# A change to a kernel

A Trainium2 kernel in Tile for eight cores. Each change is traced through the code before it is run; then its result is given, and at the end why.

## The inputs

From the reference program:

~~~python
D_MODEL = 1024
BATCH = 1
SEQ = 1024
DEPTH = 1
CTX_LEN = 256
GRID_W = 64
HG_DK = 128
HG_DV = 128
HG_HEADS = (D_MODEL // 2) // HG_DV
ML_DK = 128
ML_DV = 128
ML_HEADS = (D_MODEL // 2) // ML_DV
HG_KW = HG_HEADS * HG_DK
HG_VW = HG_HEADS * HG_DV
ML_KW = ML_HEADS * ML_DK
ML_VW = ML_HEADS * ML_DV
MIX_WIDTH = HG_VW + ML_VW
HG_CHUNK = 32
ML_CHUNK = 64
CONV_K = 3
N_EXPERTS = 16
EC_CAPACITY = 2
EXPERT_FF = 1024
NORM_EPS = 1e-6
HG_Q = 0
HG_I = HG_Q + HG_KW
HG_G = HG_I + HG_VW
HG_FF = HG_G + HG_VW
ML_Q = HG_FF + 2 * HG_KW
ML_V = ML_Q + 2 * ML_KW
ML_O = ML_V + ML_VW
ML_GATES = ML_O + ML_VW
PROJ_OUT = ML_GATES + 4 * ML_HEADS
kernel_name = "hgrn2_mlstm_ec_moe_diffusion_block"
_drawn_inputs = setup_float32
def setup_float32(seed: int = 0) -> dict:
    key = jax.random.key(0)
    ks = jax.random.split(key, 24)
    f32 = jnp.float32
    nrm = lambda k, shape, s: s * jax.random.normal(k, shape, f32)
    D = D_MODEL
    gate_base = jnp.stack([jnp.zeros((ML_HEADS,), f32), jnp.linspace(3.0, 6.0, ML_HEADS, dtype=f32)])
    ml_gate_b = (jnp.broadcast_to(gate_base, (DEPTH, 2, 2, ML_HEADS)) + nrm(ks[10], (DEPTH, 2, 2, ML_HEADS), 0.1)).reshape(DEPTH, 4 * ML_HEADS)
    return {
        "x": nrm(ks[0], (BATCH, SEQ, D), 1.0),
        "c": nrm(ks[1], (BATCH, D), 1.0),
        "ctx": nrm(ks[2], (BATCH, CTX_LEN, D), 1.0),
        "c_ctx": nrm(ks[3], (D,), 1.0),
        "ada_w": nrm(ks[4], (DEPTH, D, 6 * D), 0.5 * D ** -0.5),
        "ada_b": nrm(ks[5], (DEPTH, 6 * D), 0.02),
        "norm1_w": 1.0 + nrm(ks[6], (DEPTH, D), 0.02),
        "w_in": nrm(ks[7], (DEPTH, D, PROJ_OUT), D ** -0.5),
        "conv_w": nrm(ks[8], (DEPTH, CONV_K, CONV_K, 2 * ML_KW), 1.0 / CONV_K),
        "conv_b": nrm(ks[9], (DEPTH, 2 * ML_KW), 0.02),
        "hg_lb_logits": nrm(ks[11], (DEPTH + 1, 2, HG_KW), 0.5),
        "ml_gate_b": ml_gate_b,
        "hg_norm_w": 1.0 + nrm(ks[12], (DEPTH, HG_VW), 0.02),
        "ml_norm_w": 1.0 + nrm(ks[13], (DEPTH, ML_VW), 0.02),
        "w_out": nrm(ks[14], (DEPTH, MIX_WIDTH, D), MIX_WIDTH ** -0.5),
        "norm2_w": 1.0 + nrm(ks[15], (DEPTH, D), 0.02),
        "router_w": nrm(ks[16], (DEPTH, D, N_EXPERTS), D ** -0.5),
        "exp_w_gate": nrm(ks[17], (DEPTH, N_EXPERTS, D, EXPERT_FF), D ** -0.5),
        "exp_w_up": nrm(ks[18], (DEPTH, N_EXPERTS, D, EXPERT_FF), D ** -0.5),
        "exp_w_down": nrm(ks[19], (DEPTH, N_EXPERTS, EXPERT_FF, D), EXPERT_FF ** -0.5),
        "final_norm_w": 1.0 + nrm(ks[20], (D,), 0.02),
    }
def setup_float32(seed=0):
    import zlib
    import numpy as np
    out = dict(_drawn_inputs(seed))
    spreads = {}
    factors = {'ctx': 4.72,
     'c_ctx': 4.098,
     'ada_b': 3.038,
     'norm1_w': 8.0,
     'conv_b': 64.0,
     'hg_lb_logits': 8.0,
     'hg_norm_w': 8.0,
     'ml_norm_w': 64.0,
     'norm2_w': 8.0,
     'final_norm_w': 8.555,
     'conv_w': 3.255}
    for name, (base, spread) in spreads.items():
        noise = np.random.default_rng([zlib.crc32(name.encode()), seed]).standard_normal(out[name].shape)
        drawn = base * np.exp(spread * noise) if base else spread * noise
        out[name] = __import__('jax').numpy.asarray(drawn.astype(out[name].dtype))
    for name, factor in factors.items():
        out[name] = (out[name] * factor).astype(out[name].dtype)
    return out
def setup_inputs():
    return {k: jnp.asarray(v).astype(jnp.bfloat16) for k, v in setup_float32(0).items()}
~~~

## The kernel

This version passes the check below. Parts that the changes do not touch are left out, as marked.

~~~python
import math
import concourse.bass as bass
from concourse import mybir
from concourse.kernels.custom_comms.mesh import (
    tile_mesh_allgather_device,
    tile_mesh_alltoall_device,
)
G = [list(range(8))]
AF = mybir.ActivationFunctionType
ALU = mybir.AluOpType
BF = mybir.dt.bfloat16
F32 = mybir.dt.float32
I32 = mybir.dt.int32
U16 = mybir.dt.uint16
HF = mybir.dt.float16
AX = mybir.AxisListType
LN_S = math.log(128.0 ** -0.5 * 0.25)
EPS = 1e-6
def input_shard_spec():
    e = (None, ("core_a", "core_b", "hbm"), None, None)
    return {"exp_w_gate": e, "exp_w_up": e, "exp_w_down": e}
def dbg(nc, name, ap):
    pass
def kernel(tc, ins, outs):
    nc = tc.nc
    V, S, T, P, Y = nc.vector, nc.scalar, nc.tensor, nc.gpsimd, nc.sync
    pid = nc.partition_id()
    head = pid // 2
    dirn = pid % 2
    with (
# ... lines 31 to 35 left out
    ):
        def ps(name, shape=(128, 512), dt=F32):
            return psp.tile(list(shape), dt, name=name, tag="ps")
        def psl(name, shape=(128, 512), dt=F32):
            return plp.tile(list(shape), dt, name=name, tag="pl")
        def ld(out, in_):
            tc.keep_in_program_order(Y.dma_start(out=out, in_=in_))
        def pin(i_):
            tc.keep_in_program_order(i_)
        est = tc.sbuf_pool(name="s1", bufs=1)
# ... lines 46 to 48 left out
        ifr = cst.tile([128, 128], F32, name="ifr")
        jfr = cst.tile([128, 128], F32, name="jfr")
        iint = s1.tile([128, 128], I32, name="iint")
        jint = s1.tile([128, 128], I32, name="jint")
# ... lines 53 to 56 left out
        idf = cst.tile([128, 128], F32, name="idf")
        V.tensor_tensor(out=idf[:], in0=ifr[:], in1=jfr[:], op=ALU.is_equal)
        ij = cst.tile([128, 2, 128], BF, name="ij")
        V.tensor_copy(ij[:, 0, :], idf[:])
        idb = ij[:, 0, :]
        revb = ij[:, 1, :]
        idhc = cst.tile([128, 128], HF, name="idhc")
        idh = idhc[:]
        tmpc = s1.tile([128, 128], F32, name="tmpc")
        V.tensor_tensor(out=tmpc[:], in0=ifr[:], in1=jfr[:], op=ALU.add)
        V.tensor_scalar(out=revb, in0=tmpc[:], scalar1=127.0, scalar2=None, op0=ALU.is_equal)
        perm = s1.tile([128, 128], BF, name="perm")
        V.tensor_copy(perm[:], ij[:, bass.ds(dirn, 1), :].rearrange("p o n -> p (o n)"))
        neg = cst.tile([128, 8], F32, name="neg")
        V.memset(neg[:], -0.5)
        vT = cst.tile([128, 128], F32, name="vT")
        m1g = cst.tile([128, 8, 4], F32, name="m1g")
        scb = cst.tile([128, 8, 2], HF, name="scb")
        def start_modulation():
            vps = ps("vps", (128, 16), BF)
            T.transpose(vps[:], rowsA[:], idb[0:16, 0:16])
            cth = cst.tile([128, 16], F32, name="cth")
# ... lines 79 to 88 left out
        rowsA = cst.tile([16, 128], BF, name="rowsA")
        rowsB = cst.tile([58, 128], BF, name="rowsB")
        rowsC = cst.tile([36, 128], BF, name="rowsC")
        ld(out=rowsA[0:8, :], in_=ins["c"][0, :].rearrange("(r p) -> r p", p=128))
        ld(out=rowsA[8:16, :], in_=ins["c_ctx"][:].rearrange("(r p) -> r p", p=128))
        ada1 = s1.tile([128, 8, 256], BF, name="ada1")
# ... lines 95 to 99 left out
        xs = sx.tile([128, 10, 1024], BF, name="xs", offset=0)
        def load_block(s):
            if s < 2:
                blk = dirn * (1 - 2 * s) + s
                src = ins["ctx"][0, bass.ds(blk * 128, 128), :]
            else:
                c = s - 2
                blk = dirn * (7 - 2 * c) + c
                src = ins["x"][0, bass.ds(blk * 128, 128), :]
            ld(out=xs[:, s, :], in_=src)
# ... lines 110 to 117 left out
        m1s = cst.tile([128, 4], F32, name="m1s")
        gate1 = cst.tile([128, 4], F32, name="gate1")
# ... lines 120 to 123 left out
        wt = sa.tile([128, 8, 912], BF, name="wt")
        win = ins["w_in"][0].rearrange("(k p) n -> p k n", p=128)
        CQ, CF, CMQ, CMK, CI, CMV, CG, CGO = 0, 128, 256, 384, 512, 640, 768, 784
# ... lines 127 to 142 left out
        gbias = s1.tile([128, 16], BF, name="gbias")
        ld(out=gbias[:], in_=ins["ml_gate_b"][0, :].partition_broadcast(128))
        ada2 = sa.tile([128, 8, 512], BF, name="ada2")
        ld(out=ada2[:], in_=ins["ada_w"][0, :, bass.ds(pid * 512 + 2048, 512)].rearrange("(k p) n -> p k n", p=128))
        m2s = cst.tile([128, 4], F32, name="m2s")
# ... lines 148 to 151 left out
        acol = cst.tile([128, 2, 8], F32, name="acol")
        bcol = cst.tile([128, 2, 8], F32, name="bcol")
# ... lines 154 to 157 left out
        ss = s1.tile([128, 10], F32, name="ss")
        kT = sa.tile([128, 9, 128], HF, name="kT")
        sb = sa.tile([128, 8, 128], BF, name="sb")
        junk = kT[:].bitcast(BF).rearrange("p s n -> p (s n)")[:, 0:1024]
        junk2 = sb[:].rearrange("p s n -> p (s n)")
        rstd = s1.tile([128, 10], F32, name="rstd")
        pm = sa.tile([128, 10, 128], HF, name="pm")
# ... lines 165 to 176 left out
        u = sa.tile([128, 8, 1280], HF, name="u")
# ... lines 178 to 194 left out
        tri = s1.tile([128, 128], F32, name="tri")
        V.tensor_tensor(out=tri[:], in0=ifr[:], in1=jfr[:], op=ALU.is_ge)
        onesf = cst.tile([128, 128], F32, name="onesf")
        V.memset(onesf[:], 1.0)
        onesb = s1.tile([128, 512], BF, name="onesb")
        V.memset(onesb[:], 1.0)
        bigm = s1.tile([128, 128], BF, name="bigm")
        V.tensor_scalar(out=bigm[:], in0=tri[:], scalar1=-1e30, scalar2=1e30, op0=ALU.mult, op1=ALU.add)
        xint = s1.tile([128, 128], I32, name="xint")
        V.tensor_tensor(out=xint[:], in0=iint[:], in1=jint[:], op=ALU.bitwise_xor)
        xm = s1.tile([128, 128], F32, name="xm")
        V.tensor_copy(xm[:], xint[:])
        V.tensor_tensor(out=xm[:], in0=xm[:], in1=tri[:], op=ALU.mult)
        masks = {}
        mk_ = s1.tile([128, 128], U16, name="mask0")
        V.tensor_copy(mk_[:], idf[:])
        masks[0] = mk_
        for b in (1, 2, 4, 8):
            m = s1.tile([128, 128], U16, name=f"mask{b}")
            tm = s1.tile([128, 128], F32, name=f"tmask{b}", tag="tmask")
# ... lines 215 to 217 left out
        m = s1.tile([128, 128], U16, name="mask16")
        V.tensor_scalar(out=m[:], in0=xm[:], scalar1=16.0, scalar2=None, op0=ALU.is_ge)
        masks[16] = m
        onesw = cst.tile([128, 2, 128], BF, name="onesw")
        V.memset(onesw[:, 0, :], 1.0)
        V.memset(onesw[:, 1, :], 0.5)
        sel3 = cst.tile([96, 16], BF, name="sel3")
        for i in range(3):
            V.tensor_copy(sel3[32 * i:32 * i + 32, :], idb[32 * i:32 * i + 32, 32 * i:32 * i + 16])
        slc = cst.tile([128, 2], F32, name="slc")
        V.tensor_scalar(out=slc[:, 0:1], in0=jfr[:, 0:1], scalar1=-192.0, scalar2=None, op0=ALU.add)
        V.tensor_scalar(out=slc[:, 1:2], in0=jfr[:, 0:1], scalar1=-191.5, scalar2=None, op0=ALU.add)
        order_pe = [True]
        def mm(out, lhsT, rhs, start=True, stop=True):
            i_ = T.matmul(out, lhsT=lhsT, rhs=rhs, start=start, stop=stop)
            if order_pe[0]:
                pin(i_)
        def tr(out, in_, ident):
            i_ = T.transpose(out, in_, ident)
            if order_pe[0]:
                pin(i_)
        def warm(n):
            wp = ps("warm")
            for _ in range(n):
                mm(wp[:], lhsT=onesw[:, 0, :], rhs=g2b[:, 0:512])
        def proj(col, t0, t1, name):
            p_ = ps(name)
            for k in range(8):
                mm(p_[:, 0:t1 - t0], lhsT=wt[:, k, col:col + 128], rhs=u[:, k, t0:t1], start=(k == 0), stop=(k == 7))
            return p_
        lbc = cst.tile([128, 4], F32, name="lbc")
        V.tensor_tensor(out=lbc[:, 0:1], in0=vT[:, 56:57], in1=vT[:, 57:58], op=ALU.subtract)
        S.activation(lbc[:, 1:2], lbc[:, 0:1], AF.Tanh, scale=0.5)
        c2 = cst.tile([128, 4], F32, name="c2")
        V.tensor_scalar(out=c2[:, 0:1], in0=lbc[:, 1:2], scalar1=-0.25, scalar2=0.25, op0=ALU.mult, op1=ALU.add)
        V.tensor_scalar(out=c2[:, 1:2], in0=c2[:, 0:1], scalar1=-1.0, scalar2=None, op0=ALU.mult)
        V.tensor_scalar(out=c2[:, 2:3], in0=c2[:, 0:1], scalar1=-1.0, scalar2=1.0, op0=ALU.mult, op1=ALU.add)
        V.tensor_scalar(out=c2[:, 3:4], in0=c2[:, 0:1], scalar1=0.5, scalar2=None, op0=ALU.mult)
        ff = s1.tile([128, 1280], F32, name="ff")
        kt = s1.tile([128, 1280], HF, name="kt")
        for (t0, t1) in ((0, 256), (256, 768), (768, 1280)):
            zp = proj(CF, t0, t1, "zp")
            tf = scr.tile([128, 512], F32, name="tf", tag="scr")[:, 0:t1 - t0]
# ... lines 261 to 263 left out
        q2 = s1.tile([128, 1024], HF, name="q2")
        qt = s1.tile([128, 1024], HF, name="qt")
        for hf in range(2):
# ... lines 267 to 269 left out
            tq = scr.tile([128, 512], F32, name="tq", tag="scr")
# ... lines 271 to 273 left out
        ssb = s1.tile([128, 8, 128], BF, name="ssb")
        V.memset(ssb[:], 0.0)
        tots = {1: ff}
        for b in (1, 2, 4, 8, 16, 32, 64):
            tots[2 * b] = s1.tile([128, 1280 // (2 * b)], F32, name=f"tot{2 * b}")
        def evac_scores(sp, hf, b):
            V.copy_predicated(ssb[:, 4 * hf:4 * hf + 4, :], masks[b][:].unsqueeze(1).to_broadcast([128, 4, 128]),
                              sp[:].rearrange("p (c n) -> p c n", c=4))
        def decay_tree():
            sps = []
            for hf in range(2):
# ... lines 285 to 328 left out
        m2g = cst.tile([128, 8, 4], F32, name="m2g")
        fnw = cst.tile([128, 128], BF, name="fnw")
        rw = cst.tile([128, 8, 16], BF, name="rw")
        wo = wts.tile([128, 8, 1024], BF, name="wo", offset=32768)
        xo = wtb.tile([128, 1024], BF, name="xo")
        wg = wts.tile([128, 2, 8, 1024], BF, name="wg", offset=0)
        wu0 = wtb.tile([128, 8, 1024], BF, name="wu0")
# ... lines 336 to 341 left out
        gate2 = cst.tile([128, 4], F32, name="gate2")
# ... lines 343 to 351 left out
        cws = s1.tile([128, 20], F32, name="cws")
        cwt = s1.tile([128, 2, 2, 9], F32, name="cwt")
        cd = sx.tile([128, 20, 128], BF, name="cd", offset=0)
# ... lines 355 to 363 left out
        pads = [sx.tile([128, 18, 66], HF, name=f"pad{a}", offset=5120 + a * 2400) for a in range(2)]
        cpad = sx.tile([128, 258], HF, name="cpad", offset=9920)
        hv = s1.tile([128, 10, 128], HF, name="hv")
        mv = s1.tile([128, 10, 129], HF, name="mv")
        V.memset(mv[:, :, 128:129], 1.0)
        gts = s1.tile([128, 10, 16], F32, name="gts")
        sndA = s1.tile([128, 8, 128], BF, name="sndA")
        sndB = s1.tile([128, 8, 256], BF, name="sndB")
        def slot_of(c):
            return dirn * (7 - 2 * c) + c
        def token_major(s):
            n = 272 if s < 2 else 400
            vp = ps("vp")
            for k in range(8):
                mm(vp[:, 0:n], lhsT=u[:, k, s * 128:s * 128 + 128], rhs=wt[:, k, CI:CI + n], start=(k == 0), stop=(k == 7))
            S.activation(hv[:, s, :], vp[:, 0:128], AF.Copy)
            S.activation(mv[:, s, 0:128], vp[:, 128:256], AF.Copy)
            S.activation(gts[:, s, :], vp[:, 256:272], AF.Copy)
            if s >= 2:
                S.activation(sndB[:, bass.ds(slot_of(s - 2), 1), 128:256].rearrange("p o n -> p (o n)"), vp[:, 272:400], AF.Copy)
        def conv_proj(a, hf):
            kp = ps("kp")
            for k in range(8):
                mm(kp[:], lhsT=wt[:, k, (CMQ, CMK)[a]:(CMQ, CMK)[a] + 128], rhs=u[:, k, 256 + 512 * hf:768 + 512 * hf],
                   start=(k == 0), stop=(k == 7))
                if k == 3:
                    yield
            S.activation(pads[a][:, 1 + 8 * hf:9 + 8 * hf, 1:65], kp[:].rearrange("p (r c) -> p r c", c=64), AF.Copy)
            yield
# ... lines 393 to 405 left out
        gi = s1.tile([128, 10], F32, name="gi")
        gf = s1.tile([128, 10], F32, name="gf")
        gcl = dirn * 8 + head
        V.tensor_tensor(out=gts[:], in0=gts[:], in1=gbias[:].unsqueeze(1).to_broadcast([128, 10, 16]), op=ALU.add)
        V.tensor_copy(gi[:], gts[:, :, bass.ds(gcl, 1)].rearrange("p s o -> p (s o)"))
        V.tensor_copy(gf[:], gts[:, :, bass.ds(gcl + 4, 1)].rearrange("p s o -> p (s o)"))
        ga = s1.tile([128, 10], F32, name="ga")
# ... lines 413 to 415 left out
        lf = s1.tile([128, 10], F32, name="lf")
        V.scalar_tensor_tensor(out=lf[:], in0=gf[:], scalar=0.0, in1=ga[:], op0=ALU.min, op1=ALU.subtract)
        ce = s1.tile([128, 11], F32, name="ce")
        V.memset(ce[:, 0:1], 0.0)
        V.tensor_tensor_scan(out=ce[:, 1:11], data0=onesf[:, 0:10], data1=lf[:], initial=0.0, op0=ALU.mult, op1=ALU.add)
        bcum = s1.tile([128, 10], F32, name="bcum")
        gg = s1.tile([128, 10], F32, name="gg")
        gsc = s1.tile([128, 10], F32, name="gsc")
        gT = s1.tile([10, 128], F32, name="gT")
        lm = s1.tile([10, 128], F32, name="lm")
        cr = s1.tile([1, 11], F32, name="cr")
        crs = s1.tile([1, 10], F32, name="crs")
        cc = s1.tile([10, 1], F32, name="cc")
        mend = s1.tile([128, 11], F32, name="mend")
        mrow = s1.tile([10, 128], F32, name="mrow")
# ... lines 431 to 433 left out
        em = s1.tile([128, 10], F32, name="em")
        wk = s1.tile([128, 10], F32, name="wk")
        ws = s1.tile([128, 10], F32, name="ws")
        wi = s1.tile([10, 128], BF, name="wi")
        pex = pm[:].bitcast(BF).rearrange("p s n -> p (s n)")[:, 0:1024]
        def gates():
            gps = ps("gps")
            bp, gtp, crp, mcp = gps[:, 0:10], gps[0:10, 128:256], gps[0:1, 16:26], gps[:, 64:74]
# ... lines 442 to 490 left out
        cfs = [s1.tile([128, 129], F32, name=f"cf{i}") for i in range(4)]
        sfs = [t_[:, 0:128] for t_ in cfs]
        rB = wtb.tile([128, 8, 256], BF, name="rB")
        def hg_states():
            ktp = psl("ktp", (128, 1024), HF)
            ktq = psl("ktq", (128, 1024), HF)
# ... lines 497 to 529 left out
        mq = s1.tile([128, 1024], HF, name="mq")
        mk = s1.tile([128, 1280], HF, name="mk")
        mqk = [mq, mk]
        tc_ = sx.tile([128, 256], F32, name="tcv", offset=10496)
        tcs = [sx.tile([128, 512], F32, name=f"tcx{i}", offset=11520 + 2048 * i) for i in range(2)]
        def ctx_proj():
            kp = proj(CMK, 0, 256, "kp")
            S.activation(cpad[:, 1:257], kp[:, 0:256], AF.Copy)
        def ctx_conv():
            yc = ps("yc")
            for j in range(3):
                mm(yc[:, 0:256], lhsT=cd[:, 9 + 3 + j, :], rhs=cpad[:, j:j + 256], start=(j == 0), stop=False)
            mm(yc[:, 0:256], lhsT=cd[:, 19, :], rhs=onesb[:, 0:256], start=False, stop=True)
            S.activation(tc_[:, 0:256], yc[:, 0:256], AF.Tanh, scale=0.5)
            V.scalar_tensor_tensor(out=mk[:, 0:256], in0=tc_[:, 0:256], scalar=1.0, in1=yc[:, 0:256], op0=ALU.add, op1=ALU.mult)
        def conv(a, hf):
            yp = ps("yp")
            yv = yp[:].rearrange("p (r c) -> p r c", c=64)
# ... lines 548 to 557 left out
        mkT = sx.tile([128, 9, 128], BF, name="mkT", offset=15616)
        cb = sx.tile([128, 8, 129], BF, name="cb", offset=17920)
        def ml_states():
            mts = []
            for s in range(9):
# ... lines 563 to 608 left out
        mod2 = cst.tile([128, 32], F32, name="mod2")
        V.tensor_tensor(out=mod2[:], in0=m2g[:].rearrange("p r f -> p (r f)"), in1=vT[:, 24:56], op=ALU.add)
        a2c = cst.tile([128, 8], F32, name="a2c")
        V.scalar_tensor_tensor(out=a2c[:], in0=mod2[:, 16:24], scalar=1.0, in1=vT[:, 58:66], op0=ALU.add, op1=ALU.mult)
        b2c = mod2[:, 8:16]
        modb = cst.tile([128, 32], BF, name="modb")
        V.tensor_copy(modb[:], mod2[:])
        g1b = s1.tile([128, 1024], BF, name="g1b")
        g2b = wtb.tile([128, 1024], BF, name="g2b")
        for (dst, base) in ((g1b, 0), (g2b, 24)):
# ... lines 619 to 624 left out
        nw = cst.tile([128, 8], F32, name="nw")
        V.tensor_scalar(out=nw[:, 0:4], in0=vT[:, 66:70], scalar1=0.5 * math.sqrt(128.0), scalar2=None, op0=ALU.mult)
        V.tensor_scalar(out=nw[:, 4:8], in0=vT[:, 70:74], scalar1=0.5, scalar2=None, op0=ALU.mult)
        woh = wo[:].bitcast(HF)
        for k in range(8):
            P.tensor_tensor(out=woh[:, k, :], in0=wo[:, k, :], in1=g1b[:], op=ALU.mult)
        rwa = cst.tile([128, 8, 16], HF, name="rwa")
# ... lines 632 to 636 left out
        rbias = cst.tile([128, 16], F32, name="rbias")
# ... lines 638 to 658 left out
        xps = [psl(f"xp{hf}") for hf in range(2)]
        for hf in range(2):
            mm(xps[hf][:], lhsT=idb, rhs=xo[:, 512 * hf:512 * hf + 512], start=True, stop=False)
        gA4 = ff[:, 0:512].rearrange("p (h n) -> p h n", h=4)
        gB = xo[:].bitcast(F32)
        sth = s1.tile([128, 4], F32, name="sth")
        denp = ps("denp", (128, 8))
        nums = []
        for hf in range(2):
            wbp = ps("wbp")
            scp = ps("scp")
            for c in range(4 * hf, 4 * hf + 4):
                o0 = (c % 4) * 128
                s = c + 2
                mm(wbp[:, o0:o0 + 128], lhsT=idb[0:10, s:s + 1].to_broadcast([10, 128]), rhs=wi[:])
                mm(scp[:, o0:o0 + 128], lhsT=mk[:, s * 128:s * 128 + 128], rhs=mq[:, c * 128:c * 128 + 128])
            V.tensor_tensor(out=wq[:, 512 * hf:512 * hf + 512], in0=mq[:, 512 * hf:512 * hf + 512], in1=wbp[:], op=ALU.mult)
            V.tensor_tensor(out=pt[:, 512 * hf:512 * hf + 512], in0=pex[:, 512 * hf:512 * hf + 512], in1=scp[:], op=ALU.mult)
        op2 = ps("op2")
        mm(op2[:].rearrange("p (h n) -> p h n", h=4), lhsT=revb, rhs=rB[:, 1::2, 128:256], start=True, stop=True)
        hgp = ps("hgp")
        h3 = hgp[:].rearrange("p (h n) -> p h n", h=4)
        mm(h3, lhsT=idb, rhs=rB[:, 0::2, 0:128], start=True, stop=False)
        mm(h3, lhsT=revb, rhs=rB[:, 1::2, 0:128], start=False, stop=True)
        for h in range(4):
            S.activation(ff[:, 512 + h * 128:640 + h * 128], h3[:, h, :], AF.Square, accum_out=sth[:, h:h + 1])
        P.tensor_scalar(out=sth[:], in0=sth[:], scalar1=128 * EPS, scalar2=None, op0=ALU.add)
        P.tensor_tensor(out=sth[:], in0=sth[:], in1=neg[:, 0:4], op=ALU.pow)
        g_in = rB[:, 0::2, 128:256]
        S.activation(gA4, g_in, AF.Tanh, scale=0.5)
        V.scalar_tensor_tensor(out=gA4, in0=gA4, scalar=1.0, in1=g_in, op0=ALU.add, op1=ALU.mult)
        S.activation(gB, op2[:], AF.Tanh, scale=0.5)
        V.tensor_scalar(out=gB, in0=gB, scalar1=1.0, scalar2=None, op0=ALU.add)
        for h in range(4):
            V.scalar_tensor_tensor(out=q2[:, h * 128:h * 128 + 128], in0=h3[:, h, :], scalar=sth[:, h:h + 1], in1=gA4[:, h, :],
                                   op0=ALU.mult, op1=ALU.mult)
        for hf in range(2):
            nump = ps("nump")
            nums.append(nump)
            for c in range(4 * hf, 4 * hf + 4):
                o0 = (c % 4) * 128
                lt = pt[:, c * 128:c * 128 + 128]
                lq = wq[:, c * 128:c * 128 + 128]
                mm(nump[:, o0:o0 + 128], lhsT=lt, rhs=mv[:, c + 2, 0:128], start=True, stop=False)
                mm(nump[:, o0:o0 + 128], lhsT=lq, rhs=cb[:, c, 0:128], start=False, stop=True)
                mm(denp[:, c:c + 1], lhsT=lt, rhs=mv[:, c + 2, 128:129], start=True, stop=False)
                mm(denp[:, c:c + 1], lhsT=lq, rhs=cb[:, c, 128:129], start=False, stop=True)
        rden = s1.tile([128, 8], F32, name="rden")
        for hf in range(2):
            rs = rden[:, 4 * hf:4 * hf + 4]
            S.activation(rs, denp[:, 4 * hf:4 * hf + 4], AF.Abs)
            V.tensor_tensor(out=rs, in0=rs, in1=em[:, 2 + 4 * hf:6 + 4 * hf], op=ALU.max)
            V.reciprocal(rs, rs)
            for c in range(4 * hf, 4 * hf + 4):
                o0 = (c % 4) * 128
                dst = sndA[:, bass.ds(slot_of(c), 1), :].rearrange("p o n -> p (o n)")
                if c % 2 == 0:
                    S.activation(dst, nums[hf][:, o0:o0 + 128], AF.Copy, scale=rden[:, c:c + 1])
                else:
                    V.tensor_scalar(out=dst, in0=nums[hf][:, o0:o0 + 128], scalar1=rden[:, c:c + 1], scalar2=None, op0=ALU.mult)
        warm(2)
        mhp = ps("mhp", (128, 512), HF)
        for k in range(4):
            tr(mhp[:, k * 128:k * 128 + 128], q2[:, k * 128:k * 128 + 128], idh)
        for k in range(4):
            pin(S.activation(q2[:, 512 + k * 128:640 + k * 128], mhp[:, k * 128:k * 128 + 128], AF.Copy, scale=nw[:, k:k + 1]))
        warm(2)
        for hf in range(2):
            for k in range(4):
                mm(xps[hf][:], lhsT=q2[:, 512 + k * 128:640 + k * 128], rhs=woh[:, k, 512 * hf:512 * hf + 512], start=False, stop=False)
        dbg(nc, "mq", mq[:]); dbg(nc, "mk", mk[:])
        warm(4)
        rA = wtb.tile([128, 8, 128], BF, name="rA")
        tile_mesh_alltoall_device(tc, rA[:], sndA[:], replica_groups=G)
        esx.__exit__(None, None, None)
        esa.__exit__(None, None, None)
        esc.__exit__(None, None, None)
        est.__exit__(None, None, None)
        with tc.sbuf_pool(name="s2", bufs=1, reuse_waits="tile") as s2, tc.sbuf_pool(name="so", bufs=1, reuse_waits="tile") as so:
            wd = s2.tile([128, 2, 8, 1024], BF, name="wd")
            wu1 = s2.tile([128, 8, 1024], BF, name="wu1")
# ... lines 740 to 742 left out
            st = s2.tile([128, 16], F32, name="st")
            bst = s2.tile([128, 4, 6], F32, name="bst")
            jk = s2.tile([128, 512], F32, name="jk")
            mlp = ps("mlp")
            m3 = mlp[:].rearrange("p (h n) -> p h n", h=4)
            mm(m3, lhsT=idb, rhs=rA[:, 0::2, :], start=True, stop=False)
            mm(m3, lhsT=revb, rhs=rA[:, 1::2, :], start=False, stop=True)
            mv4 = st[:, 0:8].rearrange("p (h t) -> p h t", t=2)
            for h in range(4):
                V.bn_stats(out=bst[:, h, :], in_=m3[:, h, :])
                V.bn_aggr(out=mv4[:, h, :], in_=bst[:, h, :])
            P.tensor_scalar(out=st[:, 8:12], in0=mv4[:, :, 1], scalar1=EPS, scalar2=None, op0=ALU.add)
            P.tensor_tensor(out=st[:, 8:12], in0=st[:, 8:12], in1=neg[:, 0:4], op=ALU.pow)
            xc = so.tile([128, 4, 128], F32, name="xc", offset=0)
            mix = so.tile([128, 512], HF, name="mix", offset=2048)
# ... lines 758 to 760 left out
            for h in range(4):
                if h % 2 == 0:
                    V.tensor_scalar(out=mix[:, h * 128:h * 128 + 128], in0=xc[:, h, :], scalar1=st[:, 8 + h:9 + h], scalar2=None, op0=ALU.mult)
                else:
                    S.activation(mix[:, h * 128:h * 128 + 128], xc[:, h, :], AF.Copy, scale=st[:, 8 + h:9 + h])
            warm(9)
            mxp = ps("mxp", (128, 512), HF)
            for k in range(4):
                tr(mxp[:, k * 128:k * 128 + 128], mix[:, k * 128:k * 128 + 128], idh)
            mixT = so.tile([128, 4, 128], HF, name="mixT", offset=3072)
            for k in range(4):
                if k % 2 == 0:
                    V.tensor_scalar(out=mixT[:, k, :], in0=mxp[:, k * 128:k * 128 + 128], scalar1=nw[:, 4 + k:5 + k], scalar2=None, op0=ALU.mult)
                else:
                    S.activation(mixT[:, k, :], mxp[:, k * 128:k * 128 + 128], AF.Copy, scale=nw[:, 4 + k:5 + k])
            x1 = s2.tile([128, 1024], HF, name="x1")
            rsx = s2.tile([128, 4], F32, name="rsx")
            x1T = so.tile([128, 8, 128], HF, name="x1T", offset=10240)
            warm(1)
            for hf in range(2):
                for k in range(4):
                    mm(xps[hf][:], lhsT=mixT[:, k, :], rhs=woh[:, 4 + k, 512 * hf:512 * hf + 512], start=False, stop=(k == 3))
                V.tensor_copy(x1[:, 512 * hf:512 * hf + 512], xps[hf][:])
                S.activation(jk[:], xps[hf][:], AF.Square, accum_out=rsx[:, hf:hf + 1])
            xtps = []
            for hf in range(2):
# ... lines 787 to 789 left out
                if hf == 0:
                    V.tensor_copy(x1T[:, 0:4, :], xtp[:].rearrange("p (k n) -> p k n", k=4))
                else:
                    S.activation(x1T[:, 4:8, :], xtp[:].rearrange("p (k n) -> p k n", k=4), AF.Copy)
            warm(1)
            pay = s2.tile([128, 17], F32, name="pay")
            V.tensor_tensor(out=rsx[:, 2:3], in0=rsx[:, 0:1], in1=rsx[:, 1:2], op=ALU.add)
            P.tensor_scalar(out=pay[:, 16:17], in0=rsx[:, 2:3], scalar1=1024 * EPS, scalar2=None, op0=ALU.add)
            P.tensor_tensor(out=pay[:, 16:17], in0=pay[:, 16:17], in1=neg[:, 0:1], op=ALU.pow)
            V.tensor_scalar(out=pay[:, 16:17], in0=pay[:, 16:17], scalar1=32.0, scalar2=None, op0=ALU.mult)
            lgp = ps("lgp", (128, 16))
            for k in range(8):
                mm(lgp[:], lhsT=x1T[:, k, :], rhs=rwa[:, k, :], start=(k == 0), stop=(k == 7))
            warm(12)
            order_pe[0] = False
            lg = s2.tile([128, 16], F32, name="lg")
            V.scalar_tensor_tensor(out=lg[:], in0=lgp[:], scalar=pay[:, 16:17], in1=rbias[:], op0=ALU.mult, op1=ALU.add)
            mx = s2.tile([128, 2], F32, name="mx")
            V.tensor_reduce(out=mx[:, 0:1], in_=lg[:], axis=AX.X, op=ALU.max)
            V.tensor_scalar(out=mx[:, 0:1], in0=mx[:, 0:1], scalar1=-1.0, scalar2=None, op0=ALU.mult)
            S.activation(lg[:], lg[:], AF.Exp, bias=mx[:, 0:1], accum_out=mx[:, 1:2])
            V.reciprocal(mx[:, 1:2], mx[:, 1:2])
            V.tensor_scalar(out=pay[:, 0:16], in0=lg[:], scalar1=mx[:, 1:2], scalar2=None, op0=ALU.mult)
            dbg(nc, "pay", pay[:])
            payg = s2.tile([128, 8, 17], F32, name="payg")
            tile_mesh_allgather_device(tc, payg[:], pay[:], "R p f -> S p R f", replica_groups=G)
            gate3 = s2.tile([128, 1], F32, name="gate3")
            ld(out=gate3[:], in_=payg[:, 0, 0:1])
            for e in range(2):
                for hf in range(2):
                    ld(out=wd[:, e, 4 * hf:4 * hf + 4, :],
                       in_=ins["exp_w_down"][0, e, 512 * hf:512 * hf + 512, :].rearrange("(k p) n -> p k n", p=128))
            x1g = wts.tile([128, 8, 1024], HF, name="x1g", offset=32768)
            tile_mesh_allgather_device(tc, x1g[:], x1[:], "R p f -> S p R f", replica_groups=G)
            af = s2.tile([128, 2, 8], F32, name="af")
            V.tensor_copy(af[:].rearrange("p e r -> p r e"), payg[:, :, bass.ds(pid * 2, 2)])
            key = s2.tile([128, 2, 8], I32, name="key")
            kidx = s2.tile([128, 8], I32, name="kidx")
# ... lines 828 to 831 left out
            rinv = s2.tile([128, 8], F32, name="rinv")
            V.reciprocal(rinv[:], payg[:, :, 16])
            afr = s2.tile([128, 2, 8], HF, name="afr")
            V.tensor_tensor(out=afr[:], in0=af[:], in1=rinv[:].unsqueeze(1).to_broadcast([128, 2, 8]), op=ALU.mult)
            k3 = s2.tile([128, 3, 32], BF, name="k3")
            kres = s2.tile([128, 2, 16], F32, name="kres")
# ... lines 838 to 845 left out
            kT3 = s2.tile([96, 128], BF, name="kT3")
            V.tensor_copy(kT3[:], ktp3[:])
            arow = so.tile([128, 2, 1024], F32, name="arow", offset=4096)
            cmps = [so.tile([128, 1024], BF, name=f"cmp{i}", offset=12288 + 2048 * i) for i in range(8)]
            ohd = s2.tile([128, 8, 256], HF, name="ohd")
            ohs = s2.tile([128, 2, 1024], BF, name="ohs")
            xsT = s2.tile([128, 8, 256], HF, name="xsT")
            gcol = s2.tile([128, 2], F32, name="gcol")
            yr = []
            for e in range(2):
                for hf in range(2):
# ... lines 857 to 863 left out
                    else:
                        S.activation(arow[:, e, 512:1024], ap_[:], AF.Copy)
            def choose(e):
                rk = [ps(f"rk{hf}") for hf in range(2)]
                order = (0, 5, 4, 1, 6, 2, 7, 3)
                for n_, r in enumerate(order):
                    cm = cmps[r]
                    kc = keyf[:, e, r:r + 1]
                    if r >= 5:
                        S.activation(cm[:], arow[:, e, :], AF.Sign, scale=-1.0, bias=kc)
                    elif r == 4:
                        P.tensor_scalar(out=cm[:], in0=arow[:, e, :], scalar1=kc, scalar2=None, op0=ALU.is_lt)
                    else:
                        V.tensor_scalar(out=cm[:], in0=arow[:, e, :], scalar1=kc, scalar2=None, op0=ALU.is_lt)
                    for hf in range(2):
                        T.matmul(rk[hf][:], lhsT=onesw[:, 1 if r >= 5 else 0, :], rhs=cm[:, 512 * hf:512 * hf + 512],
                                 start=(n_ == 0), stop=(n_ == 7))
                for (t0, t1, w) in ((0, 512, 0), (512, 640, 0), (640, 1024, 1)):
                    V.tensor_scalar(out=ohs[:, e, t0:t1], in0=rk[t0 // 512][:, t0 % 512:t0 % 512 + t1 - t0], scalar1=slc[:, w:w + 1],
                                    scalar2=None, op0=ALU.is_equal)
                hp = ps("hp", (128, 1024), BF)
                for r in range(8):
                    T.transpose(hp[:, r * 128:r * 128 + 128], ohs[:, e, r * 128:r * 128 + 128], idb)
                for r in range(8):
                    if r % 2 == 0:
                        V.tensor_scalar(out=ohd[:, r, e * 128:e * 128 + 128], in0=hp[:, r * 128:r * 128 + 128], scalar1=payg[:, r, 16:17],
                                        scalar2=None, op0=ALU.mult)
                    else:
                        S.activation(ohd[:, r, e * 128:e * 128 + 128], hp[:, r * 128:r * 128 + 128], AF.Copy, scale=payg[:, r, 16:17])
            def dispatch(e):
                for kh in range(2):
                    dp = ps("dp")
                    for k in range(4 * kh, 4 * kh + 4):
                        for r in range(8):
                            T.matmul(dp[:, (k % 4) * 128:(k % 4) * 128 + 128], lhsT=x1g[:, r, k * 128:k * 128 + 128],
                                     rhs=ohd[:, r, e * 128:e * 128 + 128], start=(r == 0), stop=(r == 7))
                    for k in range(4 * kh, 4 * kh + 4):
                        dst = xsT[:, k, e * 128:e * 128 + 128]
                        src = dp[:, (k % 4) * 128:(k % 4) * 128 + 128]
                        if k % 2 == 0:
                            V.tensor_scalar(out=dst, in0=src, scalar1=a2c[:, k:k + 1], scalar2=b2c[:, k:k + 1], op0=ALU.mult, op1=ALU.add)
                        else:
                            S.activation(dst, src, AF.Identity, scale=a2c[:, k:k + 1], bias=b2c[:, k:k + 1])
                gp = ps("gp", (128, 1))
                for r in range(8):
                    T.matmul(gp[:], lhsT=ohd[:, r, e * 128:e * 128 + 128], rhs=afr[:, e, r:r + 1], start=(r == 0), stop=(r == 7))
                V.tensor_copy(gcol[:, e:e + 1], gp[:])
            def ffn(e):
                hT = s2.tile([128, 8, 128], BF, name=f"hT{e}")
                for hf in range(2):
                    gp_ = ps("gp_")
                    up_ = ps("up_")
                    for (acc, wsrc) in ((gp_, wg[:, e]), (up_, (wu0, wu1)[e])):
                        for f in range(4):
                            for k in range(8):
                                T.matmul(acc[:, f * 128:f * 128 + 128], lhsT=wsrc[:, k, (4 * hf + f) * 128:(4 * hf + f) * 128 + 128],
                                         rhs=xsT[:, k, e * 128:e * 128 + 128], start=(k == 0), stop=(k == 7))
                    th = s2.tile([128, 512], F32, name=f"th{hf}")
                    S.activation(th[:], gp_[:], AF.Tanh, scale=0.5)
                    V.scalar_tensor_tensor(out=th[:], in0=th[:], scalar=1.0, in1=gp_[:], op0=ALU.add, op1=ALU.mult)
                    V.scalar_tensor_tensor(out=hT[:, 4 * hf:4 * hf + 4, :].rearrange("p f n -> p (f n)"), in0=th[:], scalar=0.5, in1=up_[:],
                                           op0=ALU.mult, op1=ALU.mult)
                ysb = s2.tile([128, 8, 128], BF, name=f"ysb{e}")
                for hf in range(2):
                    yp_ = ps("yp_")
                    for k in range(8):
                        T.matmul(yp_[:], lhsT=hT[:, k, :], rhs=wd[:, e, k, 512 * hf:512 * hf + 512], start=(k == 0), stop=(k == 7))
                    V.scalar_tensor_tensor(out=ysb[:, 4 * hf:4 * hf + 4, :].rearrange("p f n -> p (f n)"), in0=yp_[:], scalar=gcol[:, e:e + 1],
                                           in1=g2b[:, 512 * hf:512 * hf + 512], op0=ALU.mult, op1=ALU.mult)
                yrv = s2.tile([128, 8, 128], BF, name=f"yr{e}")
                tile_mesh_alltoall_device(tc, yrv[:], ysb[:], replica_groups=G)
                yr.append(yrv)
            choose(0)
            choose(1)
            dispatch(0)
            oha = so.tile([128, 8, 2048], BF, name="oha", offset=0)
            tile_mesh_allgather_device(tc, oha[:], ohs[:].rearrange("p e n -> p (e n)"), "R p f -> S p R f", replica_groups=G)
            ffn(0)
            dispatch(1)
            ffn(1)
            zw = s2.tile([128, 8, 128], BF, name="zw")
            pin(V.tensor_scalar(out=fnw[:], in0=fnw[:], scalar1=32.0, scalar2=None, op0=ALU.mult))
            sq = s2.tile([128, 8], F32, name="sq")
            zps = [ps(f"zp{hf}") for hf in range(2)]
            def zslice(b):
                return zps[b // 4][:, (b % 4) * 128:(b % 4) * 128 + 128]
            for hf in range(2):
                T.matmul(zps[hf][:].rearrange("p (b n) -> p b n", b=4), lhsT=idb, rhs=x1g[:, 4 * hf:4 * hf + 4, bass.ds(pid * 128, 128)],
                         start=True, stop=False)
                for b in range(4 * hf, 4 * hf + 4):
                    for r in range(8):
                        T.matmul(zslice(b), lhsT=oha[:, r, b * 128:b * 128 + 128], rhs=yr[0][:, r, :], start=False, stop=False)
            for hf in range(2):
                for b in range(4 * hf, 4 * hf + 4):
                    for r in range(8):
                        T.matmul(zslice(b), lhsT=oha[:, r, 1024 + b * 128:1024 + b * 128 + 128], rhs=yr[1][:, r, :], start=False,
                                 stop=(r == 7 and b % 4 == 3))
                V.tensor_tensor(out=zw[:, 4 * hf:4 * hf + 4, :], in0=zps[hf][:].rearrange("p (b n) -> p b n", b=4),
                                in1=fnw[:].unsqueeze(1).to_broadcast([128, 4, 128]), op=ALU.mult)
                for b in range(4 * hf, 4 * hf + 4):
                    S.activation(jk[:, 0:128], zslice(b), AF.Square, accum_out=sq[:, b:b + 1])
            sqg = s2.tile([128, 8, 8], F32, name="sqg")
            tile_mesh_allgather_device(tc, sqg[:], sq[:], "R p f -> S p R f", replica_groups=G)
            zg = wts.tile([128, 8, 1024], BF, name="zg", offset=0)
            tile_mesh_allgather_device(tc, zg[:], zw[:].rearrange("p b n -> p (b n)"), "R p f -> S p R f", replica_groups=G)
            rf = s2.tile([128, 8], F32, name="rf")
            V.tensor_reduce(out=rf[:], in_=sqg[:].rearrange("p r b -> p b r"), axis=AX.X, op=ALU.add)
            P.tensor_scalar(out=rf[:], in0=rf[:], scalar1=1024 * EPS, scalar2=None, op0=ALU.add)
            P.tensor_tensor(out=rf[:], in0=rf[:], in1=neg[:, 0:8], op=ALU.pow)
            ot = wts.tile([128, 8, 1024], BF, name="ot", offset=16384)
            zg4 = zg[:].rearrange("p r (b n) -> p r b n", b=8)
            for b in range(8):
                o4 = ot[:, b, :].rearrange("p (r n) -> p r n", r=8)
                if b % 2 == 0:
                    V.tensor_scalar(out=o4, in0=zg4[:, :, b, :], scalar1=rf[:, b:b + 1], scalar2=None, op0=ALU.mult)
                else:
                    S.activation(o4, zg4[:, :, b, :], AF.Copy, scale=rf[:, b:b + 1])
                Y.dma_start(out=outs[0][0, 128 * b:128 * b + 128, :], in_=ot[:, b, :])
~~~

## The check

Each version is built for the chip and then run in the instruction-level simulator with its race detector on. The run must end, and the outputs must be finite and agree with the reference within bounds. A version can fail by a data race, a semaphore race, a deadlock, NaN or inf, wrong values, a read of memory that it has not written, or a refusal by the build. The simulator fills memory that was never written with NaN and refuses most reads of bytes that still belong to an earlier tile. Tile gives a tile its slot at its first write; tiles of one tag take their slots in the order in which the code first writes them, while other ready work may be reordered; a deadlock over slots is found when the kernel is built. The race detector takes semaphore waits and drains, with what follows from them, as order. Queue order serves between TensorE's matmuls and transposes, except in the row-tile case below; on another engine it does not order a compute instruction's write after an earlier compute instruction's read, whatever the distance. It also counts as data races, when nothing orders them, two engines on one PSUM bank and 32-partition quadrant, reads included; two matmuls from different row tiles of one tiling mode into one bank and quadrant; and two Pool instructions in which different Q7 cores both read or both write the same 16 partitions, the cores being counted from each operand's start partition. A wait on an engine's compute instruction covers its earlier compute instructions. Most reads of SBUF or PSUM bytes last written under another tensor's name are refused, padding included.

## Change 1, to the kernel above

~~~diff
--- before.py
+++ after.py
@@ -5,6 +5,8 @@
     tile_mesh_allgather_device,
     tile_mesh_alltoall_device,
 )
+from concourse.libnrt import PhysicalAddress
+from concourse.replica_groups import get_dma_mask_from_physical, logical_to_physical_core_id
 G = [list(range(8))]
 AF = mybir.ActivationFunctionType
 ALU = mybir.AluOpType
@@ -689,9 +691,6 @@
         V.scalar_tensor_tensor(out=gA4, in0=gA4, scalar=1.0, in1=g_in, op0=ALU.add, op1=ALU.mult)
         S.activation(gB, op2[:], AF.Tanh, scale=0.5)
         V.tensor_scalar(out=gB, in0=gB, scalar1=1.0, scalar2=None, op0=ALU.add)
-        for h in range(4):
-            V.scalar_tensor_tensor(out=q2[:, h * 128:h * 128 + 128], in0=h3[:, h, :], scalar=sth[:, h:h + 1], in1=gA4[:, h, :],
-                                   op0=ALU.mult, op1=ALU.mult)
         for hf in range(2):
             nump = ps("nump")
             nums.append(nump)
@@ -711,23 +710,18 @@
             V.reciprocal(rs, rs)
             for c in range(4 * hf, 4 * hf + 4):
                 o0 = (c % 4) * 128
-                dst = sndA[:, bass.ds(slot_of(c), 1), :].rearrange("p o n -> p (o n)")
-                if c % 2 == 0:
-                    S.activation(dst, nums[hf][:, o0:o0 + 128], AF.Copy, scale=rden[:, c:c + 1])
-                else:
-                    V.tensor_scalar(out=dst, in0=nums[hf][:, o0:o0 + 128], scalar1=rden[:, c:c + 1], scalar2=None, op0=ALU.mult)
-        warm(2)
+                S.activation(sndA[:, bass.ds(slot_of(c), 1), :].rearrange("p o n -> p (o n)"), nums[hf][:, o0:o0 + 128], AF.Copy,
+                             scale=rden[:, c:c + 1])
+        for h in range(4):
+            pin(V.scalar_tensor_tensor(out=q2[:, h * 128:h * 128 + 128], in0=h3[:, h, :], scalar=sth[:, h:h + 1], in1=gA4[:, h, :],
+                                   op0=ALU.mult, op1=ALU.mult))
+        warm(4)
         mhp = ps("mhp", (128, 512), HF)
         for k in range(4):
             tr(mhp[:, k * 128:k * 128 + 128], q2[:, k * 128:k * 128 + 128], idh)
         for k in range(4):
             pin(S.activation(q2[:, 512 + k * 128:640 + k * 128], mhp[:, k * 128:k * 128 + 128], AF.Copy, scale=nw[:, k:k + 1]))
-        warm(2)
-        for hf in range(2):
-            for k in range(4):
-                mm(xps[hf][:], lhsT=q2[:, 512 + k * 128:640 + k * 128], rhs=woh[:, k, 512 * hf:512 * hf + 512], start=False, stop=False)
-        dbg(nc, "mq", mq[:]); dbg(nc, "mk", mk[:])
-        warm(4)
+        warm(8)
         rA = wtb.tile([128, 8, 128], BF, name="rA")
         tile_mesh_alltoall_device(tc, rA[:], sndA[:], replica_groups=G)
         esx.__exit__(None, None, None)
@@ -763,7 +757,11 @@
                     V.tensor_scalar(out=mix[:, h * 128:h * 128 + 128], in0=xc[:, h, :], scalar1=st[:, 8 + h:9 + h], scalar2=None, op0=ALU.mult)
                 else:
                     S.activation(mix[:, h * 128:h * 128 + 128], xc[:, h, :], AF.Copy, scale=st[:, 8 + h:9 + h])
-            warm(9)
+            for hf in range(2):
+                for k in range(4):
+                    mm(xps[hf][:], lhsT=q2[:, 512 + k * 128:640 + k * 128], rhs=woh[:, k, 512 * hf:512 * hf + 512], start=False, stop=False)
+            dbg(nc, "mq", mq[:]); dbg(nc, "mk", mk[:])
+            warm(3)
             mxp = ps("mxp", (128, 512), HF)
             for k in range(4):
                 tr(mxp[:, k * 128:k * 128 + 128], mix[:, k * 128:k * 128 + 128], idh)
@@ -800,7 +798,7 @@
             lgp = ps("lgp", (128, 16))
             for k in range(8):
                 mm(lgp[:], lhsT=x1T[:, k, :], rhs=rwa[:, k, :], start=(k == 0), stop=(k == 7))
-            warm(12)
+            warm(20)
             order_pe[0] = False
             lg = s2.tile([128, 16], F32, name="lg")
             V.scalar_tensor_tensor(out=lg[:], in0=lgp[:], scalar=pay[:, 16:17], in1=rbias[:], op0=ALU.mult, op1=ALU.add)
@@ -890,6 +888,25 @@
                                         scalar2=None, op0=ALU.mult)
                     else:
                         S.activation(ohd[:, r, e * 128:e * 128 + 128], hp[:, r * 128:r * 128 + 128], AF.Copy, scale=payg[:, r, 16:17])
+            def choose_rows():
+                rank = s2.tile([128, 8], F32, name="rank")
+                nkey = s2.tile([128, 8], F32, name="nkey")
+                V.tensor_scalar(out=nkey[:], in0=keyf[:, 1, :], scalar1=-1.0, scalar2=None, op0=ALU.mult)
+                for r in (3, 0, 4, 5, 1, 6, 2, 7):
+                    if r >= 3:
+                        S.activation(cmps[r][:], arow[:, 1, :], AF.Sign, bias=nkey[:, r:r + 1], accum_out=rank[:, r:r + 1])
+                    else:
+                        V.tensor_scalar(out=cmps[r][:], in0=arow[:, 1, :], scalar1=keyf[:, 1, r:r + 1], scalar2=0.0, op0=ALU.is_gt, op1=ALU.add,
+                                        accum_out=rank[:, r:r + 1])
+                V.tensor_scalar(out=rank[:, 3:8], in0=rank[:, 3:8], scalar1=0.5, scalar2=511.5, op0=ALU.mult, op1=ALU.add)
+                oht = cmps[0][:].rearrange("p (r n) -> p r n", r=8)
+                V.tensor_tensor(out=oht, in0=ifr[:].unsqueeze(1).to_broadcast([128, 8, 128]),
+                                in1=rank[:].unsqueeze(2).to_broadcast([128, 8, 128]), op=ALU.is_equal)
+                V.tensor_tensor(out=ohd[:, :, 128:256], in0=oht, in1=payg[:, :, 16:17].to_broadcast([128, 8, 128]), op=ALU.mult)
+                hp = ps("hp", (128, 1024), BF)
+                for r in range(8):
+                    T.transpose(hp[:, r * 128:r * 128 + 128], oht[:, r, :], idb)
+                S.activation(ohs[:, 1, :], hp[:], AF.Copy)
             def dispatch(e):
                 for kh in range(2):
                     dp = ps("dp")
@@ -934,16 +951,20 @@
                 tile_mesh_alltoall_device(tc, yrv[:], ysb[:], replica_groups=G)
                 yr.append(yrv)
             choose(0)
-            choose(1)
             dispatch(0)
-            oha = so.tile([128, 8, 2048], BF, name="oha", offset=0)
-            tile_mesh_allgather_device(tc, oha[:], ohs[:].rearrange("p e n -> p (e n)"), "R p f -> S p R f", replica_groups=G)
+            choose_rows()
+            ohas = [so.tile([128, 8, 1024], BF, name=f"oha{e}", offset=16384 * e) for e in range(2)]
+            tile_mesh_allgather_device(tc, ohas[0][:], ohs[:, 0, :], "R p f -> S p R f", replica_groups=G)
             ffn(0)
+            tile_mesh_allgather_device(tc, ohas[1][:], ohs[:, 1, :], "R p f -> S p R f", replica_groups=G)
             dispatch(1)
             ffn(1)
-            zw = s2.tile([128, 8, 128], BF, name="zw")
+            zg = wts.tile([128, 2, 8, 260], F32, name="zg", offset=0)
+            P.memset(zg[:], 0.0)
+            zw = s2.tile([128, 2, 260], F32, name="zw")
+            zwb = zw[:].bitcast(BF)
+            sqs = zw[:, :, 256:260]
             pin(V.tensor_scalar(out=fnw[:], in0=fnw[:], scalar1=32.0, scalar2=None, op0=ALU.mult))
-            sq = s2.tile([128, 8], F32, name="sq")
             zps = [ps(f"zp{hf}") for hf in range(2)]
             def zslice(b):
                 return zps[b // 4][:, (b % 4) * 128:(b % 4) * 128 + 128]
@@ -952,30 +973,44 @@
                          start=True, stop=False)
                 for b in range(4 * hf, 4 * hf + 4):
                     for r in range(8):
-                        T.matmul(zslice(b), lhsT=oha[:, r, b * 128:b * 128 + 128], rhs=yr[0][:, r, :], start=False, stop=False)
+                        T.matmul(zslice(b), lhsT=ohas[0][:, r, b * 128:b * 128 + 128], rhs=yr[0][:, r, :], start=False, stop=False)
             for hf in range(2):
                 for b in range(4 * hf, 4 * hf + 4):
                     for r in range(8):
-                        T.matmul(zslice(b), lhsT=oha[:, r, 1024 + b * 128:1024 + b * 128 + 128], rhs=yr[1][:, r, :], start=False,
+                        T.matmul(zslice(b), lhsT=ohas[1][:, r, b * 128:b * 128 + 128], rhs=yr[1][:, r, :], start=False,
                                  stop=(r == 7 and b % 4 == 3))
-                V.tensor_tensor(out=zw[:, 4 * hf:4 * hf + 4, :], in0=zps[hf][:].rearrange("p (b n) -> p b n", b=4),
+                V.tensor_tensor(out=zwb[:, hf, 0:512].rearrange("p (b n) -> p b n", b=4), in0=zps[hf][:].rearrange("p (b n) -> p b n", b=4),
                                 in1=fnw[:].unsqueeze(1).to_broadcast([128, 4, 128]), op=ALU.mult)
-                for b in range(4 * hf, 4 * hf + 4):
-                    S.activation(jk[:, 0:128], zslice(b), AF.Square, accum_out=sq[:, b:b + 1])
-            sqg = s2.tile([128, 8, 8], F32, name="sqg")
-            tile_mesh_allgather_device(tc, sqg[:], sq[:], "R p f -> S p R f", replica_groups=G)
-            zg = wts.tile([128, 8, 1024], BF, name="zg", offset=0)
-            tile_mesh_allgather_device(tc, zg[:], zw[:].rearrange("p b n -> p (b n)"), "R p f -> S p R f", replica_groups=G)
+                for b in range(4):
+                    S.activation(jk[:, 0:128], zslice(4 * hf + b), AF.Square, accum_out=sqs[:, hf, b:b + 1])
+            ot = wts.tile([128, 8, 1024], BF, name="ot", offset=18432)
             rf = s2.tile([128, 8], F32, name="rf")
-            V.tensor_reduce(out=rf[:], in_=sqg[:].rearrange("p r b -> p b r"), axis=AX.X, op=ALU.add)
-            P.tensor_scalar(out=rf[:], in0=rf[:], scalar1=1024 * EPS, scalar2=None, op0=ALU.add)
-            P.tensor_tensor(out=rf[:], in0=rf[:], in1=neg[:, 0:8], op=ALU.pow)
-            ot = wts.tile([128, 8, 1024], BF, name="ot", offset=16384)
-            zg4 = zg[:].rearrange("p r (b n) -> p r b n", b=8)
-            for b in range(8):
-                o4 = ot[:, b, :].rearrange("p (r n) -> p r n", r=8)
-                if b % 2 == 0:
-                    V.tensor_scalar(out=o4, in0=zg4[:, :, b, :], scalar1=rf[:, b:b + 1], scalar2=None, op0=ALU.mult)
-                else:
-                    S.activation(o4, zg4[:, :, b, :], AF.Copy, scale=rf[:, b:b + 1])
-                Y.dma_start(out=outs[0][0, 128 * b:128 * b + 128, :], in_=ot[:, b, :])
+            with tc.collective(replica_groups=G, shared_outs=[zg[:]], sems=2) as cc:
+                for arm in tc.SwitchCoreId([mybir.EngineType.Pool], n=128):
+                    r = arm.logical % 8
+                    dst = logical_to_physical_core_id(arm.logical - r, 0)
+                    pa = PhysicalAddress.from_phys(dst, node_id=0)
+                    mask = get_dma_mask_from_physical(int(arm), dst)
+                    for hf in range(2):
+                        cc.remote_dma(zg[:, hf, r, :], zw[:, hf, :], remote_sem=cc.sems[hf], pid=pa.pnc, routing_id=pa.rid,
+                                      dma_engine_mask=mask)
+                    if r == 0:
+                        for hf in range(2):
+                            n = sum(bin(get_dma_mask_from_physical(logical_to_physical_core_id(arm.logical + i, 0), dst)).count("1")
+                                    for i in range(8))
+                            cc.wait_inc(cc.sems[hf], n, acquire=[zg[:, hf]])
+            zgb = zg[:].bitcast(BF)
+            for hf in range(2):
+                rfh = rf[:, 4 * hf:4 * hf + 4]
+                V.tensor_reduce(out=rfh, in_=zg[:, hf, :, 256:260].rearrange("p r b -> p b r"), axis=AX.X, op=ALU.add)
+                P.tensor_scalar(out=rfh, in0=rfh, scalar1=1024 * EPS, scalar2=None, op0=ALU.add)
+                P.tensor_tensor(out=rfh, in0=rfh, in1=neg[:, 0:4], op=ALU.pow)
+                for j in range(4):
+                    b = 4 * hf + j
+                    o4 = ot[:, b, :].rearrange("p (r n) -> p r n", r=8)
+                    src = zgb[:, hf, :, 128 * j:128 * j + 128]
+                    if b % 2 == 0:
+                        V.tensor_scalar(out=o4, in0=src, scalar1=rf[:, b:b + 1], scalar2=None, op0=ALU.mult)
+                    else:
+                        S.activation(o4, src, AF.Copy, scale=rf[:, b:b + 1])
+                    Y.dma_start(out=outs[0][0, 128 * b:128 * b + 128, :], in_=ot[:, b, :])
~~~

### Trace

1. The hunks, in order.
 - Imports: three address and mask helpers.
 - The `q2[:, 0:512]` products move behind the `sndA` writes and are pinned. All `sndA` writes go to ScalarE. `warm` counts change (tag `ps`).
 - The `xps` matmuls over `q2[:, 512:1024]` move from before the pool exits to after the `mix` writes.
 - `warm(12)` becomes `warm(20)`.
 - New `choose_rows()`: `rank`, `nkey`, `cmps`, `ohd[:, :, 128:256]`, `hp`, `ohs[:, 1, :]`.
 - `oha` is split into `ohas[0]` (offset 0) and `ohas[1]` (offset 16384), with two gathers.
 - `zg` and `zw` get new shapes, `ot` a new offset. Two gathers become one custom collective with two semaphores.

2. Reordered `q2`. The first write is now `pin(V.scalar_tensor_tensor(out=q2[:, h * 128...` with `h3`, `sth`, `gA4`. `hgp` keeps its `ps` slot past both `nump` tiles. Can that starve the ring? In first-write order the tiles are `denp`, four of `wbp`/`scp`, `op2`, `hgp`, `nump`, `nump`, `warm`, `mhp`. `wbp`/`scp` end with `wq`/`pt`, `op2` with the `gB` tanh, and `hgp` with products whose inputs `sth` and `gA4` are both computed earlier; being pinned, they also follow the `rden` reciprocals. No holder waits for a later tile, so no cycle appears.

3. `sndA` writes. Trips c=0, 3, 7 write slots `dirn*(7-2c)+c`: 0, 3, 7 for dirn 0 and 7, 4, 0 for dirn 1. All eight slots are written before the alltoall, and `rden[:, c]` is ready for each. Closed.

4. The moved matmuls read `q2` after `est.__exit__`, and `q2` is `s1.tile([128, 1024], HF)`. Could a new tile already own those bytes? The printed `s1` tiles before `q2` include four [128,128] tiles (512+512+512+256 B), `ada1` 4096, `tri`, `onesb`, `bigm`, `xint`, `xm` (2816), six masks (1536) and `tmask` 512, `ff` 5120, `kt` 2560, plus small ones. That puts `q2` near 18 to 20 KiB from the `s1` base. The next pool opens with `wd`, 2*8*1024*2 = 32768 bytes. If the bases agree, `q2` lies under `wd`.

5. When is `wd` written? Its loads follow `ld(out=gate3[:], in_=payg[:, 0, 0:1])` under `keep_in_program_order`. That load needs `payg`, which needs `pay`, `lgp`, `x1T`, then `xps`, the accumulator of the moved matmuls. So `wd` is written after those reads by data flow, and `q2` still holds its own bytes. Releases also depend on a tile's accessors. The pool base and the `wu1` load lie in left-out lines, so they cannot be read here; what is printed closes without a fault.

6. `xps` accumulation. The group starts with `mm(xps[hf][:], lhsT=idb...start=True`, continues with the `q2` products and then `mixT` with `stop=(k == 3)`. The `q2` products only change position; they keep `start=False`. The Trainium skill's PSUM page says a matmul without `first_mm` adds where the bit is set. Each `xps` tile has its own bank, so `warm` and `mlp` cannot clear those bits. Correct sum.

7. `choose_rows` ranking. For r<3 it counts `arow > key` directly, with op1 add and `accum_out`. For r>=3 the sum of Sign(arow − key) is gt − lt, and with one self tie gt + lt = 1023, so gt = 0.5*sum + 511.5. The code uses exactly `scalar1=0.5, scalar2=511.5` on `rank[:, 3:8]`. Top key: sum −1023 gives 0. Last: 1023 gives 1023. Is `ifr` the free index? `slc` takes `jfr[:, 0:1]` as the slot on the partition, so `ifr` runs along free; it lives in `cst`. Distinct keys are assumed already by `choose`, whose 191.5 offset counts one self tie. Agreement holds.

8. Buffers of `choose_rows`. Each `cmps[r]` is a junk output; `oht` then overwrites `cmps[0]`, same tensor and tracked. `rank` is fully written over eight trips, columns 0 to 7. `ohd` gets token × slot × scale, as `choose` gives after its transposes. `hp` is 1024 BF16 = 2048 bytes, one bank. Each transpose writes unit-step runs of 128, and the Trainium skill says such pairs land at their own addresses. `ohs[:, 1, :]` becomes slot × token, as before. VectorE writes 2-byte data only to SBUF here. Closed.

9. `ohas`. Each is 8*1024*2 = 16384 bytes: 0–16384 and 16384–32768, the old span. `ohas[0]` covers `arow` (4096–12288) and `cmps` 0–1; its gather is written after `choose_rows`, so it waits for them. `ohas[1]` covers `cmps` 2–7, also finished. Indices change from `1024 + b*128` to `b*128` in `ohas[1]`, matching.

10. `zg` and `ot`. `zg` is 2*8*260*4 = 16640 bytes at 0; `ot` is 18432–34816. `ot` therefore overlaps `x1g` (32768 onward) by 2048 bytes. Last read of `x1g`: the identity matmuls that open `zps`. `ot` depends on `zg`, which depends on the complete `zps`, and the tile release orders it besides. `P.memset(zg[:], 0.0)` waits for the `wg` readers in `ffn(1)`. No fault.

11. Payload packing. `zwb` per half is 520 BF16 elements: 0–511 the values, then 512–519 the four fp32 sums (256:260). The hf=0 and hf=1 trips write all 2080 bytes before sending. The reader takes `128*j` to `128*j+128` with j≤3, ending at 512, and 256:260 of the same `zg`. Layout and names match.

12. The collective. `r = arm.logical % 8` and the destination is `arm.logical - r`, so rank 0 for r = 0, 3 or 7. Rank 0 fills `zg[:, hf, 0..7, :]`. Its wait counts n = the sum of eight mask popcounts on a semaphore per half, so hf=1 arrivals cannot satisfy the hf=0 wait. `acquire=[zg[:, hf]]` ties the later reduce to that wait. Can a remote write land before rank 0's memset? `shared_outs=[zg[:]]` hands that tile to the collective after the memset, which is the line for that order.

13. Ranks 1 to 7 receive nothing and wait for nothing. Their `zg` stays 0, their sums 0, `rf` = (1024e-6)^-0.5 ≈ 31, so their `outs` come out as zeros: finite, but wrong if compared on those cores. Rank 0 has all eight blocks and writes every row of `outs[0]`. The printed lines do not say from which core the result is taken. The memset, needed only where no block arrives, and the explicit `if r == 0` show a design in which rank 0 holds the result.

14. The tail on rank 0. `rfh` is columns 0–3, then 4–7; `neg[:, 0:4]` matches. Pool reads only SBUF. b=0, 3, 7 write `ot[:, b, :]` from (hf, j) = (0,0), (0,3), (1,3), then row 128b. Correct.

15. Weighing. No certain race, cycle or unwritten read appears. First in doubt are the zero outputs of ranks 1–7 (wrong values, if those are compared); next is `q2` after its pool exit. The riskiest new access is rank 0's read of remotely written `zg`, closed by `cc.wait_inc(cc.sems[hf], n, acquire=[zg[:, hf]])`. The forecast is a narrow pass, with wrong values as the main alternative.

Verdict before the run: it passes the check (chance of passing: 57 in 100).

### Result

The version passed the check.

## Why change 1 passed

A near version read memory that it had not written, or went out of bounds:

~~~text
concourse.bass_interp.WorkerFailure: Worker process crashed during simulation: 3 (exit code 1), 6 (exit code 1), 7 (exit code 1), 8 (exit code 1)
Worker 3 raised RuntimeError: Attempt to read data for sbuf tensor zw_2246 (id: 191) accessed memory that's potentially conflicting with
- kT_239 (line 161, id: 34)
(The other workers' errors are in this exception's `raised`, and on stderr.)
~~~

From that version to this one:

~~~diff
--- before.py
+++ after.py
@@ -960,8 +960,9 @@
             dispatch(1)
             ffn(1)
-            zg = wts.tile([128, 2, 8, 528], BF, name="zg", offset=0)
+            zg = wts.tile([128, 2, 8, 260], F32, name="zg", offset=0)
             P.memset(zg[:], 0.0)
-            zw = s2.tile([128, 2, 528], BF, name="zw")
-            sqs = zw[:, :, 512:528].bitcast(F32)
+            zw = s2.tile([128, 2, 260], F32, name="zw")
+            zwb = zw[:].bitcast(BF)
+            sqs = zw[:, :, 256:260]
             pin(V.tensor_scalar(out=fnw[:], in0=fnw[:], scalar1=32.0, scalar2=None, op0=ALU.mult))
             zps = [ps(f"zp{hf}") for hf in range(2)]
@@ -979,5 +980,5 @@
                         T.matmul(zslice(b), lhsT=ohas[1][:, r, b * 128:b * 128 + 128], rhs=yr[1][:, r, :], start=False,
                                  stop=(r == 7 and b % 4 == 3))
-                V.tensor_tensor(out=zw[:, hf, 0:512].rearrange("p (b n) -> p b n", b=4), in0=zps[hf][:].rearrange("p (b n) -> p b n", b=4),
+                V.tensor_tensor(out=zwb[:, hf, 0:512].rearrange("p (b n) -> p b n", b=4), in0=zps[hf][:].rearrange("p (b n) -> p b n", b=4),
                                 in1=fnw[:].unsqueeze(1).to_broadcast([128, 4, 128]), op=ALU.mult)
                 for b in range(4):
@@ -999,7 +1000,8 @@
                                     for i in range(8))
                             cc.wait_inc(cc.sems[hf], n, acquire=[zg[:, hf]])
+            zgb = zg[:].bitcast(BF)
             for hf in range(2):
                 rfh = rf[:, 4 * hf:4 * hf + 4]
-                V.tensor_reduce(out=rfh, in_=zg[:, hf, :, 512:528].bitcast(F32)[:, :, 0:4].rearrange("p r b -> p b r"), axis=AX.X, op=ALU.add)
+                V.tensor_reduce(out=rfh, in_=zg[:, hf, :, 256:260].rearrange("p r b -> p b r"), axis=AX.X, op=ALU.add)
                 P.tensor_scalar(out=rfh, in0=rfh, scalar1=1024 * EPS, scalar2=None, op0=ALU.add)
                 P.tensor_tensor(out=rfh, in0=rfh, in1=neg[:, 0:4], op=ALU.pow)
@@ -1007,5 +1009,5 @@
                     b = 4 * hf + j
                     o4 = ot[:, b, :].rearrange("p (r n) -> p r n", r=8)
-                    src = zg[:, hf, :, 128 * j:128 * j + 128]
+                    src = zgb[:, hf, :, 128 * j:128 * j + 128]
                     if b % 2 == 0:
                         V.tensor_scalar(out=o4, in0=src, scalar1=rf[:, b:b + 1], scalar2=None, op0=ALU.mult)
~~~

The change could most easily break in what each core sends. `cc.remote_dma(zg[:, hf, r, :], zw[:, hf, :], ...)` reads a whole half of `zw`, so every byte of that half must first be written under that name. The check's rule decides the case: most reads of bytes that still belong to an earlier tile are refused, and the message below shows such a refusal for `zw`.

Here a half is 260 F32, or 1040 bytes. `zwb[:, hf, 0:512]` writes 1024 of them as a bitcast of the same tile, and four `accum_out=sqs[:, hf, b:b + 1]` write F32 columns 256 to 259, the other 16. Nothing is left over.

The near version declared `zw = s2.tile([128, 2, 528], BF, name="zw")` with `sqs = zw[:, :, 512:528].bitcast(F32)`. That is eight F32 columns, of which b = 0 to 3 wrote four. BF columns 520 to 527 of each half, 16 bytes, were never written. The message names a read of `zw_2246` that meets bytes of `kT_239`; it does not name the reading instruction, but the remote send is the only reader of `zw` in the code. The line that prevents it is `zw = s2.tile([128, 2, 260], F32, name="zw")`, with `sqs = zw[:, :, 256:260]`.

On a chip. No chip run of this version is shown, and a pass in the simulator leaves that open.

The trace in hindsight. Step 11 decided it: all 2080 bytes of `zw` are written before sending.

Step 2 is false: "In first-write order the tiles are `denp`, four of `wbp`/`scp`". `denp` is first written inside the `nump` loop, after the first `nump`, so the four come first. Its "No holder waits for a later tile" falls with it: the reads that free the first `nump` need `rden`, and so `denp`, a later tile. The run reported no deadlock over it.

Step 10's "`zg`, which depends on the complete `zps`" is not true of the contents of `zg` on ranks 1 to 7. There `zg` holds only the memset; the order of `ot` behind `x1g` stands all the same, the step's tile release included.

Step 7 took the axis of `ifr` from left-out lines by inference, step 5 rested partly on left-out lines, and step 12 guessed that `shared_outs` orders the memset. The run raised no fault on these. Step 13 is false where it says that ranks 1 to 7 "wait for nothing". `cc.wait_inc` only announces a count, and the reduce stands after the arms join, so on every core it waits for the largest count that any arm announced; on ranks 1 to 7 the join supplies that count. The zeros of step 13 did not fail the check; why is not printed.

To carry over. When sums are packed behind data in one tile that is then sent whole, count the bytes each writer fills against the bytes the send reads, since most reads of padding that nothing writes are refused.
